# A change to a kernel

A Trainium2 kernel in Tile for eight cores. Each change is traced through the code before it is run; then its result is given, and at the end why.

## The inputs

From the reference program:

~~~python
D_MODEL = 1024
BATCH = 1
SEQ = 512
DEPTH = 1
HEAD_DIM = 64
A_HEADS = 8
A_KV_HEADS = 2
B_HEADS = 8
B_KV_HEADS = 2
WINDOW = 128
BLOCK = 128
GRID_W = 64
ROPE_THETA = 10000.0
N_EXPERTS = 32
TOP_K = 4
D_FF = 1024
MOE_BLOCK = 128
SWIGLU_LIMIT = 7.0
SWIGLU_ALPHA = 1.702
LN_EPS = 1e-5
RMS_EPS = 1e-6
NEG_INF = -1e30
DN_ALPHA = (2.0 * DEPTH) ** 0.25
DN_BETA = (8.0 * DEPTH) ** -0.25
A_Q = A_HEADS * HEAD_DIM
A_KV = A_KV_HEADS * HEAD_DIM
B_Q = B_HEADS * HEAD_DIM
B_KV = B_KV_HEADS * HEAD_DIM
IN_SPLITS = (A_Q, A_KV, A_KV, B_Q, B_KV, B_KV, D_MODEL, D_MODEL)
IN_WIDTH = sum(IN_SPLITS)
IN_OFFSETS = tuple(int(o) for o in np.cumsum(IN_SPLITS)[:-1])
ALIBI_SLOPES = tuple(2.0 ** (-8.0 * (h + 1) / A_HEADS) for h in range(A_HEADS))
kernel_name = "hybrid_window_grid_attn_moe_deepnorm"
~~~

The reference program's inputs, by name, type and shape, before any split over the cores:

~~~text
x: bfloat16 [1, 512, 1024]
ln0_g: bfloat16 [1024]
ln0_b: bfloat16 [1024]
w_in: bfloat16 [1, 1024, 3584]
a_sink: bfloat16 [1, 8]
b_q_norm: bfloat16 [1, 64]
b_k_norm: bfloat16 [1, 64]
w_branch_a: bfloat16 [1, 512, 1024]
w_branch_b: bfloat16 [1, 512, 1024]
w_out: bfloat16 [1, 1024, 1024]
ln1_g: bfloat16 [1, 1024]
ln1_b: bfloat16 [1, 1024]
w_router: bfloat16 [1, 1024, 32]
b_router: bfloat16 [1, 32]
w_gate: bfloat16 [1, 32, 1024, 1024]
b_gate: bfloat16 [1, 32, 1024]
w_up: bfloat16 [1, 32, 1024, 1024]
b_up: bfloat16 [1, 32, 1024]
w_down: bfloat16 [1, 32, 1024, 1024]
b_down: bfloat16 [1, 32, 1024]
ln2_g: bfloat16 [1, 1024]
ln2_b: bfloat16 [1, 1024]
~~~

## The kernel

This version passes the check below. Parts that the changes do not touch are left out, as marked.

~~~python
import numpy as np
import concourse.bass as bass
from concourse import mybir
F32 = mybir.dt.float32
BF = mybir.dt.bfloat16
ALU = mybir.AluOpType
ACTF = mybir.ActivationFunctionType
AX = mybir.AxisListType
CORES = ("core_a", "core_b", "hbm")
GROUP = [list(range(8))]
ALPHA = 2.0 ** 0.25
NEG = -1e30
CAP = 128
def input_shard_spec():
    e = (None, CORES, None, None)
    b = (None, CORES, None)
    return {"w_gate": e, "w_up": e, "w_down": e, "b_gate": b, "b_up": b}
def _tables():
    tok = np.arange(512)
    row, col = tok // 64, tok % 64
    inv = 10000.0 ** (-np.arange(16, dtype=np.float64) * (2.0 / 32))
    ang_r = (row[:, None] * inv[None, :]).reshape(4, 128, 16).transpose(1, 0, 2).reshape(128, 64)
    ang_c = (col[:, None] * inv[None, :])[:128]
    ang = np.concatenate([ang_r, ang_c], 1)
    f32 = np.concatenate([np.cos(ang), np.sin(ang)], 1).astype(np.float32)
    return f32, (2.0 ** -(np.arange(8) + 1.0)).astype(np.float32).reshape(1, 8)
def build(tc, ins, outs):
# ... lines 28 to 37 left out
    cst = es.enter_context(tc.tile_pool(name="cst", bufs=1))
    wpool = es.enter_context(tc.tile_pool(name="wp", bufs=13))
    es_p = ExitStack()
    ps = [es_p.enter_context(tc.tile_pool(name="psA", bufs=1, space=bass.MemoryType.PSUM))]
    nbufs = {"bank": 5, "sm": 2, "o": 1}
    def bank(shape, dt=F32, name="bank", tag="bank"):
        return ps[0].tile(shape, dt, name=name, tag=tag, bufs=nbufs[tag])
    def small(shape, dt=F32, name="small"):
        return bank(shape, dt, name, "sm")
    def unit(name):
        return [wpool.tile([128, 4, 1024], BF, name=f"{name}{i}", tag="unit") for i in range(2)]
# ... lines 49 to 52 left out
    pa1 = es_1.enter_context(tc.tile_pool(name="pa1", bufs=1))
    pa = es_a.enter_context(tc.tile_pool(name="pa", bufs=1))
    xt = pa1.tile([128, 4, 1024], BF, name="xt")
    wi = pa1.tile([128, 8, 640], BF, name="wi")
    x_nat = x.rearrange("(t p) d -> p t d", p=128)
    def wslice(dst0, off, n):
        nc.sync.dma_start(out=wi[:, :, dst0:dst0 + n], in_=w_in[:, :, bass.ds(off, n)])
    tf = cst.tile([128, f32t.shape[1]], F32, name="tf")
    tb = cst.tile([128, 640], BF, name="tb")
    ident, selr, ones, tri, iota = [tb[:, i * 128:(i + 1) * 128] for i in range(5)]
    nc.gpsimd.memset(ones, 1.0)
    nc.gpsimd.affine_select(out=ident, in_=ones, pattern=[[1, 128]], base=0, channel_multiplier=-1, compare_op=ALU.is_equal, fill=0.0)
    gbr = pa1.tile([16, 128], BF, name="gbr")
    gbr1 = pa1.tile([16, 128], BF, name="gbr1")
    grow = pa1.tile([1, 192], BF, name="grow")
# ... lines 68 to 85 left out
    biasA = cst.tile([128, 384], BF, name="biasA")
    nc.gpsimd.iota(biasA[:], pattern=[[-1, 384]], base=128, channel_multiplier=1, allow_small_or_imprecise_dtypes=True)
    nc.gpsimd.affine_select(out=selr[0:6, :], in_=ones[0:6, :], pattern=[[0, 128]], base=-4, channel_multiplier=1, compare_op=ALU.is_ge, fill=0.0)
    xo = cst.tile([128, 512], BF, name="xo")
    wr = cst.tile([128, 8, 32], BF, name="wr")
    brow = cst.tile([1, 32], BF, name="brow")
    bdn = cst.tile([32, 1024], BF, name="bdn")
    bgr = cst.tile([64, 128], BF, name="bgr")
    brows = cst.tile([128, 1024], BF, name="brows")
    nc.gpsimd.memset(brows[:], 0.0)
    nc.gpsimd.memset(brows[32:33, :], 1.0)
    vrow = cst.tile([8, 512], BF, name="vrow")
    vb = [cst.tile([128, 512], BF, name=nm_) for nm_ in ("g0b", "b0b", "g1b", "b1b", "g2b", "b2b")]
# ... lines 99 to 116 left out
    def stream(dst, src):
        d = nc.sync.dma_start(out=dst, in_=src)
        n_ = len(chain)
        depth = 8 if n_ < 18 else 4 if n_ < 76 else 6
        if len(chain) >= depth:
            tc.add_manual_dep(d.ins, chain[-depth].ins.name,
                              mybir.DependencyInfo(mybir.DependencyClass.Sync, mybir.DependencyReason.DATA),
                              reason="bounded backlog")
        chain.append(d)
        for _ in range(min(len(smalls), 1 if len(chain) % 5 else 2)):
            dst_, src_ = smalls.pop(0)
            nc.sync.dma_start(out=dst_, in_=src_)
    def stream_mat(dst, m):
        v = m.rearrange("(k p) n -> p k n", p=128)
        for k in range(8):
            stream(dst[k // 4][:, k % 4, :], v[:, k, :])
# ... lines 133 to 140 left out
    seltw = cst.tile([128, 256], BF, name="seltw")
    selt = seltw[:].rearrange("p (t m) -> p t m", t=4)
    hmf = cst.tile([128, 2, 64], F32, name="hmf")
    halfm = hmf[:].rearrange("p a b -> p (a b)")
    idf = cst.tile([128, 128], F32, name="idf")
    identf = idf[:]
    mhalf = cst.tile([128, 8], F32, name="mhalf")
    nc.vector.memset(mhalf[:], -0.5)
    def rsqrt(o, v, n):
        nc.gpsimd.tensor_tensor(out=o, in0=v, in1=mhalf[:, 0:n], op=ALU.pow)
    xT = pa.tile([128, 8, 512], BF, name="xT")
    st6 = pa1.tile([128, 4, 2, 6], F32, name="st6")
    mv = pa1.tile([128, 4, 2], F32, name="mv")
    gcf = cst.tile([128, 4, 8], F32, name="gcf")
    gb4 = cst.tile([128, 8, 4], BF, name="gb4")
    nat = pa.tile([128, 4, 6, 64], BF, name="nat")
    kA = pa.tile([128, 512], BF, name="kA")
    nc.gpsimd.memset(nat[:, :, 5, :], 0.0)
    nc.gpsimd.memset(kA[64:128, :], 0.0)
    warm = cst.tile([1, 8], F32, name="warm")
# ... lines 161 to 163 left out
    def warm_pe(n):
        for _ in range(n):
            tc.keep_in_program_order(nc.tensor.matmul(heat0[:], lhsT=ones, rhs=ones.unsqueeze(1).broadcast_to([128, 4, 128]), start=True, stop=True))
# ... lines 167 to 171 left out
        nc.scalar.copy(out=xT[:, :, t * 128:(t + 1) * 128], in_=tp[:])
# ... lines 173 to 182 left out
    gqk = pa1.tile([128, 2, 64], F32, name="gqk")
    nc.scalar.copy(out=gqk[:].rearrange("p a d -> p (a d)"), in_=gqs[:])
    for t in range(4):
        nc.vector.bn_aggr(out=mv[:, t, :], in_=st6[:, t, :, :])
    rstd = pa.tile([128, 4], F32, name="rstd")
    vep = pa1.tile([128, 4], F32, name="vep")
    sv = pa1.tile([128, 4, 3], F32, name="sv")
    nc.vector.tensor_scalar(out=vep[:], in0=mv[:, :, 1], scalar1=1e-5, scalar2=None, op0=ALU.add)
    nc.vector.tensor_scalar(out=sv[:, :, 0], in0=mv[:, :, 0], scalar1=-1.0, scalar2=None, op0=ALU.mult)
    wp_ = pa.tile([128, 8, 640], BF, name="wpr")
    wl = pa.tile([128, 8, 128], BF, name="wl")
# ... lines 194 to 198 left out
    st6r = pa1.tile([128, 4, 3, 2], BF, name="st6r")
# ... lines 200 to 203 left out
    shi = pa.tile([4, 640], BF, name="shi")
    slo = pa.tile([4, 640], BF, name="slo")
    def fold_act(c0, c1):
        for k in range(8):
            nc.scalar.activation(wp_[:, k, c0:c1], wi[:, k, c0:c1], ACTF.Copy, scale=gcf[:, 0, k:k + 1])
    def colsum(c0, c1):
        sA = small([4, 512], name="sA")
        n = c1 - c0
        for k in range(8):
            nc.tensor.matmul(sA[:, 0:n], lhsT=gb4[:, k, :], rhs=wi[:, k, c0:c1], start=(k == 0), stop=(k == 7))
        nc.scalar.copy(out=shi[:, c0:c1], in_=sA[:, 0:n])
        nc.vector.tensor_sub(out=slo[:, c0:c1], in0=sA[:, 0:n], in1=shi[:, c0:c1])
# ... lines 216 to 223 left out
    skc = cst.tile([128, 2], F32, name="skc")
    nc.vector.tensor_copy(out=skc[:], in_=skp[:])
    nsk = cst.tile([128, 2], F32, name="nsk")
# ... lines 227 to 233 left out
    rows = pa.tile([6, 512], BF, name="rows")
    nc.scalar.copy(out=rows[:], in_=rp[:])
# ... lines 236 to 241 left out
    cosG = pa.tile([128, 4, 2, 64], F32, name="cosG")
    sinG = pa.tile([128, 4, 2, 64], F32, name="sinG")
    gsw = pa1.tile([128, 2, 64], F32, name="gsw")
# ... lines 245 to 249 left out
        for tg, gsrc, dst in ((trig[0], gqk, cosG), (trig[1], gsw, sinG)):
# ... lines 251 to 262 left out
    nc.gpsimd.tensor_copy(out=identf, in_=ident)
    def spread(i, dst):
        bp = bank([128, 512], name="bp")
        for h in range(2):
            mm = (nc.tensor.matmul(bp[h * 64:(h + 1) * 64, :], lhsT=ident[0:8, 2 * i - 4 + h:2 * i - 3 + h].broadcast_to([8, 64]), rhs=vrow[:], start=True, stop=True))
            if i < 4:
                tc.keep_in_program_order(mm)
        nc.scalar.copy(out=dst[:], in_=bp[:])
    gps1 = small([128, 2, 8], BF, name="gps1")
    nc.tensor.transpose(gps1[:].rearrange("p a k -> p (a k)"), gbr1[:], ident[0:16, 0:16])
    nc.vector.tensor_copy(out=gcf[:, 2:4], in_=gps1[:])
    wrf = cst.tile([128, 8, 2, 32], F32, name="wrf")
    onesf = cst.tile([128, 128], F32, name="onesf")
    nc.gpsimd.memset(onesf[:], 1.0)
    epsr = cst.tile([1, 2, 2], F32, name="epsr")
# ... lines 278 to 280 left out
    for i in range(2):
        nc.gpsimd.tensor_mul(out=wrf[:, :, i, :], in0=wr[:], in1=gcf[:, 2 + i, :].unsqueeze(2).broadcast_to([128, 8, 32]))
    pa2 = es_a.enter_context(tc.tile_pool(name="pa2", bufs=1, reuse_waits="tile"))
    R = pa.tile([128, 512], F32, name="R")
    Rp = small([128, 512], name="Rp")
    nc.tensor.matmul(Rp[:], lhsT=selr[0:6, :], rhs=rows[:], start=True, stop=True)
    colsum(256, 384)
    vt = pa.tile([128, 4, 128], BF, name="vt")
    sq = pa.tile([128, 4, 2, 64], F32, name="sq")
    ms = pa.tile([128, 4, 2], F32, name="ms")
    fs = pa.tile([128, 4, 2], F32, name="fs")
    t1 = pa.tile([128, 4, 128], F32, name="t1")
    t2 = pa.tile([128, 4, 128], F32, name="t2")
    qk = pa.tile([128, 4, 2, 64], F32, name="qk", tag="sq")
    for hh in range(2):
        hs = slice(hh * 2, hh * 2 + 2)
        pq = pns[hh][:, :, 0:128]
        nc.scalar.activation(sq[:, hs].rearrange("p t q d -> p t (q d)"), pq, ACTF.Square)
        nc.vector.tensor_mul(out=t1[:, hs], in0=pq, in1=cosG[:, hs].rearrange("p t q d -> p t (q d)"))
        pqv = pq.rearrange("p t (b s j) -> p t b s j", s=2, j=16)
        sg = sinG[:, hs].rearrange("p t q (b s j) -> p t (q b) s j", s=2, j=16)
        t2v = t2[:, hs].rearrange("p t (b s j) -> p t b s j", s=2, j=16)
        for s in range(2):
            nc.vector.tensor_mul(out=t2v[:, :, :, s, :], in0=pqv[:, :, :, 1 - s, :], in1=sg[:, :, :, s, :])
        if hh == 0:
            nc.scalar.copy(out=R[:], in_=Rp[:])
    rsb = rstd[:].unsqueeze(2).broadcast_to([128, 4, 2])
    nc.vector.reduce_sum(out=ms[:], in_=sq[:], axis=AX.X)
    nc.vector.tensor_mul(out=ms[:], in0=ms[:], in1=rsb)
# ... lines 310 to 315 left out
    qkA = pa.tile([128, 512], BF, name="qkA")
    def colproj(c0):
        pt = bank([128, 512], name="pt")
        for k in range(8):
            nc.tensor.matmul(pt[:], lhsT=wp_[:, k, c0:c0 + 128], rhs=xT[:, k, :], start=(k == 0), stop=False)
        for sx in (shi, slo):
            nc.tensor.matmul(pt[:], lhsT=sx[:, c0:c0 + 128], rhs=rows[0:4, :], start=False, stop=(sx is slo))
        return pt
    pA = colproj(256)
    nc.vector.scalar_tensor_tensor(out=qkA[:], in0=pA[:], scalar=0.125, in1=R[:], op0=ALU.mult, op1=ALU.mult)
    nc.vector.tensor_mul(out=kA[0:64, :], in0=pA[64:128, :], in1=R[64:128, :])
    def stats(nm, me, nq, ei):
        pm = bank([128, 2], name="pm")
        pin = tc.keep_in_program_order if nm == "l1" else lambda i: i
        pin(nc.tensor.matmul(pm[:], lhsT=onesf[0:1, :], rhs=epsr[:, ei, :], start=True, stop=False))
        for q in range(nq):
            pin(nc.tensor.matmul(pm[:], lhsT=halfm, rhs=me[:, q, :], start=False, stop=(q == nq - 1)))
        nmu = cst.tile([128, 1], F32, name=nm + "nmu")
        var = cst.tile([128, 1], F32, name=nm + "var")
        rr = cst.tile([128, 1], F32, name=nm + "rr")
        nc.vector.tensor_scalar(out=nmu[:], in0=pm[:, 0:1], scalar1=-1.0, scalar2=None, op0=ALU.mult)
        nc.vector.scalar_tensor_tensor(out=var[:], in0=nmu[:], scalar=pm[:, 0:1], in1=pm[:, 1:2], op0=ALU.mult, op1=ALU.add)
        rsqrt(rr[:], var[:], 1)
        return nmu, rr
    me0 = cst.tile([128, 1, 2], F32, name="me0")
    xoj = cst.tile([128, 512], BF, name="xoj", tag="sqj2")
    xoq = cst.tile([128, 512], BF, name="xoq", tag="sqj")
# ... lines 343 to 345 left out
    h0a = cst.tile([128, 512], F32, name="h0a", tag="ha")
    nc.gpsimd.tensor_scalar(out=h0a[:], in0=xo[:], scalar1=nmu0[:, 0:1], scalar2=rr0[:, 0:1], op0=ALU.add, op1=ALU.mult)
    nc.gpsimd.affine_select(out=tri, in_=ones, pattern=[[1, 128]], base=0, channel_multiplier=-1, compare_op=ALU.is_gt, fill=0.0)
    nc.gpsimd.iota(iota, pattern=[[1, 128]], base=0, channel_multiplier=0, allow_small_or_imprecise_dtypes=True)
    nc.gpsimd.memset(seltw[:], 0.0)
    o_ps = bank([128, 512], name="o_ps", tag="o")
# ... lines 352 to 354 left out
    def span(kind, t):
        if kind == "B":
            return 0, 4
        return max(t - 1, 0), min(t + 2, 4)
    def scores(i):
# ... lines 360 to 362 left out
        if kind == "B":
            nc.tensor.matmul(sc[:], lhsT=qT[:, t * 128:(t + 1) * 128], rhs=kT[:], start=True, stop=False)
            nc.tensor.matmul(sc[:], lhsT=qlT[:, t * 128:(t + 1) * 128], rhs=kT[:], start=False, stop=True)
        else:
            n = (k1 - k0) * 128
            off = (k0 - (t - 1)) * 128
            nc.tensor.matmul(sc[:, 0:n], lhsT=qkA[:, t * 128:(t + 1) * 128], rhs=kA[:, k0 * 128:k1 * 128], start=True, stop=False)
            nc.tensor.matmul(sc[:, 0:n], lhsT=ident, rhs=biasA[:, off:off + n], start=False, stop=True)
        sc_of[i] = sc
    soft = {}
    def attend1(i):
# ... lines 374 to 376 left out
        nm = pa2.tile([128, 1], F32, name="nm", bufs=4)
        mx = pa2.tile([128, 1], F32, name="mx", bufs=4)
        nc.vector.reduce_max(out=mx[:], in_=sc[:, 0:n], axis=AX.X)
        if kind == "A":
            nc.vector.tensor_scalar(out=nm[:], in0=mx[:], scalar1=-1.0, scalar2=nsink, op0=ALU.mult, op1=ALU.min)
        else:
            nc.vector.tensor_scalar(out=nm[:], in0=mx[:], scalar1=-1.0, scalar2=None, op0=ALU.mult)
        pr = wsc[0][:, b3, :]
        sm = pa2.tile([128, 1], F32, name="sm", bufs=4)
        nc.scalar.activation(pr[:, 0:n], sc[:, 0:n], ACTF.Exp, bias=nm[:, 0:1], accum_out=sm[:, 0:1])
        if kind == "A":
            es_ = pa2.tile([128, 1], F32, name="es_", bufs=2)
            nc.scalar.activation(es_[:], sink, ACTF.Exp, bias=nm[:, 0:1])
        soft[i] = (pr, sm, es_ if kind == "A" else None)
    def attend2(i):
        kind, t = order[i]
        k0, k1 = span(kind, t)
        nk, n, b3 = k1 - k0, (k1 - k0) * 128, i % 3
        pr, sm, es_ = soft.pop(i)
        pn_ = wsc[0][:, 3 + b3, :]
        pS = wsc[0][:, 6 + b3, :].rearrange("p (j q) -> p j q", j=4)
        if kind == "A":
            nc.vector.tensor_add(out=sm[:], in0=sm[:], in1=es_[:])
        ri = pa2.tile([128, 1], F32, name="ri", bufs=4)
        nc.vector.reciprocal(out=ri[:], in_=sm[:])
        nc.vector.tensor_scalar(out=pn_[:, 0:n], in0=pr[:, 0:n], scalar1=ri[:, 0:1], scalar2=None, op0=ALU.mult)
        pT = small([128, 4, 128], BF, name="pT")
        for j in range(nk):
            nc.tensor.transpose(pT[:, j, :], pn_[:, j * 128:(j + 1) * 128], ident)
        nc.scalar.copy(out=pS[:, 0:nk, :], in_=pT[:, 0:nk, :])
        c0 = 0 if kind == "A" else 64
        for j in range(nk):
            nc.tensor.matmul(o_ps[c0:c0 + 64, t * 128:(t + 1) * 128], lhsT=vt[:, k0 + j, c0:c0 + 64], rhs=pS[:, j, :], start=(j == 0), stop=(j == nk - 1))
    scx = pa1.tile([128, 4, 1024], BF, name="scx", tag="xt")
    gat = scx[:, 0, :].rearrange("p (i f) -> p i f", i=2)
    grecv = scx[:, 1, :].rearrange("p (r i f) -> p r i f", r=8, i=2)
    def gate(i):
        pg = colproj(384 + 128 * i)
        gt = pa2.tile([128, 512], F32, name="gt", tag="gt", bufs=2)
        nc.vector.tensor_mul(out=gt[:], in0=pg[:], in1=R[:])
        return gt
    fold_act(384, 640)
# ... lines 419 to 421 left out
    wsc.append(pa1.tile([128, 10, 512], BF, name="wsc", tag="wi"))
    nc.vector.tensor_mul(out=fs[:], in0=fs[:], in1=rsb)
    nc.vector.tensor_scalar(out=fs[:, :, 0], in0=fs[:, :, 0], scalar1=0.125, scalar2=None, op0=ALU.mult)
    nc.vector.tensor_mul(out=qk[:].rearrange("p t q d -> p (t q) d"), in0=t1[:].rearrange("p t (q d) -> p (t q) d", q=2),
                         in1=fs[:].rearrange("p t q -> p (t q)").unsqueeze(2).broadcast_to([128, 8, 64]))
    nc.scalar.copy(out=nat[:, :, 0:2, :], in_=qk[:, :, 0, :].unsqueeze(2).broadcast_to([128, 4, 2, 64]))
    nc.scalar.copy(out=nat[:, :, 2, :], in_=qk[:, :, 1, :])
    nc.vector.tensor_sub(out=nat[:, :, 4, :], in0=qk[:, :, 0, :], in1=nat[:, :, 0, :])
    nc.vector.tensor_sub(out=nat[:, :, 3, :], in0=qk[:, :, 1, :], in1=nat[:, :, 2, :])
# ... lines 431 to 438 left out
    for i, (c, nm_) in enumerate(((0, "qT"), (2, "kT"), (4, "qlT"))):
        tq = tqA[:, i, :] if i < 2 else tqB[:]
        for t in range(4):
            nc.tensor.transpose(tq[:, t * 128:(t + 1) * 128], nat[:, t, c:c + 2, :].rearrange("p c d -> p (c d)"), ident)
        tl = pa.tile([128, 512], BF, name=nm_)
        (nc.scalar.copy if i != 1 else nc.vector.tensor_copy)(out=tl[:], in_=tq)
        qkT.append(tl)
    qT, kT, qlT = qkT
    gts.append(gate(1))
    attend1(2)
    attend2(1)
# ... lines 450 to 479 left out
    def add_stats(nm, dst, ops, ei):
        me = cst.tile([128, 2, 2], F32, name=nm + "me")
        sqj = cst.tile([128, 512], BF, name=nm + "sq", tag="sqj")
        for q in range(2):
            in0, sc_, in1 = ops(qs[q])
            nc.vector.scalar_tensor_tensor(out=dst[:, qs[q]], in0=in0, scalar=sc_, in1=in1, op0=ALU.mult, op1=ALU.add, accum_out=me[:, q, 0:1])
            nc.scalar.activation(sqj[:, qs[q]], dst[:, qs[q]], ACTF.Square, accum_out=me[:, q, 1:2])
        return me
    nc.gpsimd.tensor_mul(out=h0a[:], in0=h0a[:], in1=g0b[:])
    nc.gpsimd.tensor_add(out=h0a[:], in0=h0a[:], in1=b0b[:])
    heat0 = bank([128, 512], name="heat0")
    for i in range(6):
        tc.keep_in_program_order(nc.tensor.matmul(heat0[:], lhsT=ident, rhs=wb[0][:, 0, 0:512], start=True, stop=True))
    spread(2, g1b)
    spread(3, b1b)
    gvs = grecv.rearrange("p r i f -> p (r i) f")
    mer = scx[:, 3, 0:512].rearrange("p (n f) -> p n f", n=8)
    for a_, w_ in ((0, 4), (4, 2), (6, 2)):
# ... lines 498 to 504 left out
        m1 = pa2.tile([128, w_, 64], F32, name="m1", tag="m1", bufs=2)
        m2_ = pa2.tile([128, w_, 64], F32, name="m2_", tag="m2", bufs=2)
# ... lines 507 to 514 left out
    for k in range(8):
        tc.keep_in_program_order(nc.tensor.matmul(scp[:].rearrange("p i e -> p (i e)"), lhsT=onesf[:, 0:64], rhs=wrf[:, k].rearrange("p i e -> p (i e)"), start=(k == 0), stop=False))
    tc.keep_in_program_order(nc.tensor.matmul(scp[:, 1, :], lhsT=ones[0:1, 0:64], rhs=brow[:], start=False, stop=True))
    rsc = cst.tile([64, 2, 32], F32, name="rsc")
    pre = pa2.tile([128, 512], F32, name="pre")
# ... lines 520 to 524 left out
    hT = pa2.tile([128, 4, 128], F32, name="hT", tag="gt", bufs=2)
    nc.vector.tensor_copy(out=hT[:, 0:2], in_=ht[0][:])
    nc.scalar.copy(out=hT[:, 2:4], in_=ht[1][:])
    nc.scalar.copy(out=rsc[:], in_=scp[:])
    h1 = cst.tile([128, 512], F32, name="h1")
    h1b = cst.tile([128, 512], BF, name="h1b")
    nc.vector.scalar_tensor_tensor(out=h1[:], in0=pre[:], scalar=nmu1[:, 0:1], in1=g1b[:], op0=ALU.add, op1=ALU.mult)
    lg = bank([64, 32], name="lg")
    for j in range(4):
        for h in range(2):
            tc.keep_in_program_order(nc.tensor.matmul(lg[:], lhsT=hT[:, j, h * 64:(h + 1) * 64], rhs=wrf[:, h * 4 + j, 0, :], start=(h == 0 and j == 0), stop=(h == 1 and j == 3)))
    lgs = cst.tile([64, 32], F32, name="lgs")
    tc.keep_in_program_order(nc.vector.scalar_tensor_tensor(out=lgs[:], in0=rsc[:, 0, :], scalar=nmu1[0:64, 0:1], in1=lg[:], op0=ALU.mult, op1=ALU.add))
    tc.keep_in_program_order(nc.vector.scalar_tensor_tensor(out=lgs[:], in0=lgs[:], scalar=rr1[0:64, 0:1], in1=rsc[:, 1, :], op0=ALU.mult, op1=ALU.add))
    es_p.close()
    ps[0] = es.enter_context(tc.tile_pool(name="psB", bufs=1, space=bass.MemoryType.PSUM))
# ... lines 541 to 543 left out
    pb = es.enter_context(tc.tile_pool(name="pb", bufs=1, reuse_waits="tile"))
    xs = pb.tile([128, 4, 8, 128], BF, name="xs")
    h1all = pb.tile([128, 4, 1024], BF, name="h1all")
    cx = pb.tile([128, 4, 4], F32, name="cx")
    rsr = [pb.tile([128, 4, 512], BF, name=f"rsr{h}") for h in range(2)]
    top = cst.tile([64, 8], F32, name="top")
    tc.keep_in_program_order(nc.vector.max(out=top[:], in_=lgs[:]))
    ntop = cst.tile([64, 1], F32, name="ntop")
    tc.keep_in_program_order(nc.vector.tensor_scalar(out=ntop[:], in0=top[:, 0:1], scalar1=-1.0, scalar2=None, op0=ALU.mult))
    ex = cst.tile([64, 32], F32, name="ex")
    nc.scalar.activation(ex[:], lgs[:], ACTF.Exp, bias=ntop[:, 0:1])
    tc.keep_in_program_order(nc.vector.scalar_tensor_tensor(out=h1b[:], in0=h1[:], scalar=rr1[:, 0:1], in1=b1b[:], op0=ALU.mult, op1=ALU.add))
    exm = cst.tile([64, 32], F32, name="exm")
    esum = cst.tile([64, 1], F32, name="esum")
    nc.vector.scalar_tensor_tensor(out=exm[:], in0=lgs[:], scalar=top[:, 3:4], in1=ex[:], op0=ALU.is_ge, op1=ALU.mult, accum_out=esum[:, 0:1])
    nc.vector.reciprocal(out=esum[:], in_=esum[:])
    comb = cst.tile([64, 32], F32, name="comb")
    nc.vector.tensor_scalar(out=comb[:], in0=exm[:], scalar1=esum[:, 0:1], scalar2=None, op0=ALU.mult)
    with tc.collective(replica_groups=GROUP, shared_outs=[cx[:]], sems=1, stream="c") as cc:
        inc = cc.remote_dma_broadcast_einops(cx[:], comb[:], remote_sem=cc.sems[0], rearrange="R (t p) (S e) -> S (R p) t e", sizes={"p": 16})
        cc.wait_inc(cc.sems[0], inc, acquire=[cx[:]])
    for h in range(2):
        hs = slice(h * 512, (h + 1) * 512)
        with tc.collective(replica_groups=GROUP, shared_outs=[h1all[:, :, hs]], sems=1, stream=f"h{h}") as cc:
            inc = cc.remote_dma_broadcast_einops(h1all[:, :, hs], h1b[h * 64:(h + 1) * 64, :], remote_sem=cc.sems[0],
                                                 repeat="R (t p) f -> S (R p) t f", sizes={"p": 16})
            cc.wait_inc(cc.sems[0], inc, acquire=[h1all[:, :, hs]])
    ctp = bank([32, 64], name="ctp")
    nc.tensor.transpose(ctp[:], comb[:], identf[0:64, 0:64])
    ctb = cst.tile([32, 64], BF, name="ctb")
    nc.scalar.copy(out=ctb[:], in_=ctp[:])
    h1a = cst.tile([128, 512], F32, name="h1a", tag="ha")
    tc.keep_in_program_order(nc.vector.scalar_tensor_tensor(out=h1[:], in0=h1[:], scalar=rr1[:, 0:1], in1=b1b[:], op0=ALU.mult, op1=ALU.add))
    nc.scalar.mul(h1a[:], h1[:], ALPHA)
    gu = [[pb.tile([128, 8, 128], BF, name=f"gu{i}{b}") for b in range(2)] for i in range(2)]
    sgs = [pb.tile([128, 8, 128], BF, name=f"sg{b}") for b in range(2)]
    tc.keep_in_program_order(nc.scalar.activation(warm[:], mhalf[0:1, :], ACTF.Sigmoid))
    yTs = [pb.tile([128, 4, 128], BF, name=f"yT{h}") for h in range(2)]
# ... lines 582 to 587 left out
    s16 = pb.tile([128, 16], F32, name="s16")
    tc.keep_in_program_order(nc.vector.reduce_sum(out=s16[:], in_=ident.rearrange("p (b j) -> p j b", j=16), axis=AX.X))
    tc.keep_in_program_order(nc.vector.tensor_copy(out=seltw[:, 0:240].rearrange("p (t m) -> p t m", t=3)[:, :, 0:16], in_=s16[:].unsqueeze(1).broadcast_to([128, 3, 16])))
    tc.keep_in_program_order(nc.vector.tensor_copy(out=seltw[:, 240:256], in_=s16[:]))
    onehot = pb.tile([128, 4, 128], BF, name="onehot")
    tc.keep_in_program_order(nc.gpsimd.tensor_copy(out=onehot[:], in_=ident[:, 0:4].unsqueeze(2).broadcast_to([128, 4, 128])))
    tc.keep_in_program_order(nc.gpsimd.memset(onehot[32:33, :, :], 1.0))
    heat = bank([128, 512], name="heat")
    spread(4, g2b)
    spread(5, b2b)
    for i in range(4):
        nc.tensor.matmul(heat[:], lhsT=ident, rhs=g1b[:], start=True, stop=True)
    msk = pb.tile([128, 4, 4], BF, name="msk")
    nc.vector.tensor_scalar(out=msk[:], in0=cx[:], scalar1=0.0, scalar2=None, op0=ALU.is_gt)
    rk = bank([128, 20], name="rk")
    fl = lambda a: a.rearrange("p t e -> p (t e)")
    nc.tensor.matmul(rk[:, 0:16], lhsT=tri, rhs=fl(msk[:]), start=True, stop=False)
    for t in range(3):
        nc.tensor.matmul(rk[:, 4 * t + 4:16].rearrange("p (t e) -> p t e", e=4), lhsT=ones, rhs=msk[:, t, :].unsqueeze(1).broadcast_to([128, 3 - t, 4]), start=False, stop=(t == 2))
    for t in range(4):
        nc.tensor.matmul(rk[:, 16:20], lhsT=ones, rhs=msk[:, t, :], start=(t == 0), stop=(t == 3))
    for i in range(2):
        tc.keep_in_program_order(nc.tensor.matmul(heat[:], lhsT=tri, rhs=g1b[:], start=True, stop=True))
    cnt = pb.tile([1, 5], mybir.dt.int32, name="cnt")
    nc.vector.tensor_scalar(out=cnt[:, 0:4], in0=rk[0:1, 16:20], scalar1=1.0, scalar2=float(CAP), op0=ALU.max, op1=ALU.min)
    nc.vector.reduce_max(out=cnt[:, 4:5], in_=rk[0:1, 16:20], axis=AX.X)
    rnk = pb.tile([128, 4, 4], F32, name="rnk")
    bigm = pb.tile([128, 4, 4], F32, name="bigm")
# ... lines 616 to 618 left out
    sel = [pb.tile([128, 4, 128], BF, name=f"sel{t}") for t in range(4)]
    for e in range(4):
        for t in range(4):
            nc.vector.tensor_scalar(out=sel[t][:, e, :], in0=iota, scalar1=rnk[:, t, e:e + 1], scalar2=None, op0=ALU.is_equal)
    shp = {}
    lds, ns = nc.values_load_multi_w_load_instructions(cnt[0:1, 0:4], engines=[g.engine for g in engs], min_val=1, max_val=128,
        skip_runtime_bounds_check_because="the vector engine clamps the counts to [1, CAP] before the load")
    for eng in engs:
        for e in range(4):
            shp[eng, e] = eng.shape_register(e)
        pat = [[(1, ns[e])] if eng is nc.tensor else [(1, ns[e]), (128, 4)] for e in range(4)]
        eng.move_shape([shp[eng, e] for e in range(4)], pat)
    shp1 = [nc.vector.shape_register(4 + e) for e in range(4)]
# ... lines 632 to 634 left out
    cxh = pb.tile([128, 2, 4, 4], BF, name="cxh")
    cxb, cxl = cxh[:, 0], cxh[:, 1]
    nc.vector.tensor_copy(out=cxb, in_=cx[:])
    nc.vector.tensor_sub(out=cxl, in0=cx[:], in1=cxb)
    def gather(es_):
        for k4, e in [(a, b) for a in range(2) for b in es_]:
            px = bank([128, 4, 128], name="px")
            for k in range(4):
                kk = k4 * 4 + k
                for t in range(4):
                    nc.tensor.matmul(dyn(nc.tensor, e, px[:, k, :]), lhsT=h1all[:, t, kk * 128:(kk + 1) * 128], rhs=dyn(nc.tensor, e, sel[t][:, e, :]), start=(t == 0), stop=(t == 3))
            o_ = xs[:, e, k4 * 4:k4 * 4 + 4, :]
            if k4:
                nc.scalar.activation(dyn(nc.scalar, e, o_), dyn(nc.scalar, e, px[:]), ACTF.Copy)
            else:
                nc.vector.tensor_copy(out=dyn(nc.vector, e, o_), in_=dyn(nc.vector, e, px[:]))
    wsl = pb.tile([128, 4], F32, name="wsl")
    def slot_weights():
        wps = bank([128, 4, 2], name="wps")
        for e in range(4):
            for t in range(4):
                nc.tensor.matmul(wps[:, e, :], lhsT=sel[t][:, e, :], rhs=cxh[:, :, t, e], start=(t == 0), stop=(t == 3))
        nc.vector.reduce_sum(out=wsl[:], in_=wps[:], axis=AX.X)
    selT = pb.tile([128, 4, 4, 128], BF, name="selT")
    bgf = cst.tile([128, 2, 4, 8], F32, name="bgf")
    bgp = bank([128, 64], BF, name="bgp")
    nc.tensor.transpose(bgp[:], bgr[:], ident[0:64, 0:64])
    nc.vector.tensor_copy(out=bgf[:].rearrange("p i e f -> p (i e f)"), in_=bgp[:])
    ys = pb.tile([128, 4, 1024], BF, name="ys")
    part = pb.tile([128, 4, 1024], BF, name="part", tag="xs")
    pacc = pb.tile([128, 4, 1024], BF, name="pacc")
    acts, downs = {}, {}
    def load_gu(e):
        wg, wu = unit(f"wg{e}"), unit(f"wu{e}")
        stream_mat(wg, ins["w_gate"][0, e])
        stream_mat(wu, ins["w_up"][0, e])
        return wg, wu
    def load_d(e):
        wd = unit(f"wd{e}")
        v = ins["w_down"][0, e].rearrange("(k p) n -> p k n", p=128)
        if e < 3:
            stream_mat(wd, ins["w_down"][0, e])
            downs[e] = lambda f, h: wd[f // 4][:, f % 4, h * 512:(h + 1) * 512]
        else:
            hv = [w_[:].rearrange("p k n -> p (k n)").rearrange("p (f n) -> p f n", f=8) for w_ in wd]
            for h in range(2):
                for q in range(4):
                    stream(hv[h][:, 2 * q:2 * q + 2, :], v[:, 2 * q:2 * q + 2, h * 512:(h + 1) * 512])
            downs[e] = lambda f, h: hv[h][:, f, :]
    dv1 = lambda e, ap: ap.shape_from_register(shp1[e])
    def proj(e, i, w_, f4):
        pg = bank([128, 4, 128], name="pg")
        for f in range(4):
            ff = f4 * 4 + f
            fs_ = slice(ff * 128, (ff + 1) * 128)
            if i:
                nc.tensor.matmul(dyn(nc.tensor, e, pg[:, f, :]), lhsT=brows[:, fs_], rhs=dyn(nc.tensor, e, onehot[:, e, :]), start=True, stop=False)
            for k in range(8):
                nc.tensor.matmul(dyn(nc.tensor, e, pg[:, f, :]), lhsT=w_[k // 4][:, k % 4, fs_],
                                 rhs=dyn(nc.tensor, e, xs[:, e, k, :]), start=(i == 0 and k == 0), stop=(k == 7))
        return pg
    def gate(e, wg):
        g2, sg = gu[0][e % 2], sgs[e % 2]
        for f4 in range(2):
            fs_ = slice(f4 * 4, f4 * 4 + 4)
            pg = proj(e, 0, wg, f4)
            for f in range(4):
                ff = f4 * 4 + f
                nc.vector.tensor_scalar(out=dv1(e, g2[:, ff, :]), in0=dv1(e, pg[:, f, :]), scalar1=bgf[:, 0, e, ff:ff + 1], scalar2=7.0, op0=ALU.add, op1=ALU.min)
            nc.scalar.activation(dyn(nc.scalar, e, sg[:, fs_]), dyn(nc.scalar, e, g2[:, fs_]), ACTF.Sigmoid, scale=1.702)
        for f4 in range(2):
            fs_ = slice(f4 * 4, f4 * 4 + 4)
            nc.vector.tensor_mul(out=sg[:, fs_], in0=sg[:, fs_], in1=g2[:, fs_])
        acts[e] = sg
    def up(e, wu):
        uc, sg = gu[1][e % 2], acts[e]
        at = pb.tile([128, 8, 128], BF, name="at", bufs=2)
        for f4 in range(2):
            fs_ = slice(f4 * 4, f4 * 4 + 4)
            pg = proj(e, 1, wu, f4)
            nc.vector.tensor_scalar(out=dyn(nc.vector, e, uc[:, fs_]), in0=dyn(nc.vector, e, pg[:]), scalar1=8.0, scalar2=-6.0, op0=ALU.min, op1=ALU.max)
            nc.vector.tensor_mul(out=at[:, fs_], in0=uc[:, fs_], in1=sg[:, fs_])
        acts[e] = at
    def gate_up(e):
        wg, wu = load_gu(e)
        gate(e, wg)
        up(e, wu)
    def down(e, h, py, fs_):
        for f in fs_:
            tc.keep_in_program_order(nc.tensor.matmul(py[:], lhsT=acts[e][:, f, :], rhs=downs[e](f, h), start=(f == 0), stop=(f == 7)))
        if 7 in fs_:
            nc.scalar.activation(ys[:, e, h * 512:(h + 1) * 512], py[:], ACTF.Identity, scale=wsl[:, e:e + 1])
    def down_t(e, h):
        pyT = bank([128, 4, 128], name="pyT")
        for nb in range(4):
            for f in range(8):
                nc.tensor.matmul(dyn(nc.tensor, e, pyT[:, nb, :]), lhsT=downs[e](f, h)[:, nb * 128:(nb + 1) * 128],
                                 rhs=dyn(nc.tensor, e, acts[e][:, f, :]), start=(f == 0), stop=(f == 7))
        if h:
            nc.scalar.activation(dyn(nc.scalar, e, yTs[h][:]), dyn(nc.scalar, e, pyT[:]), ACTF.Copy)
        else:
            nc.vector.tensor_copy(out=dyn(nc.vector, e, yTs[h][:]), in_=dyn(nc.vector, e, pyT[:]))
    def turn(e, h):
        py = bank([128, 4, 128], BF, name="py")
        for nb in range(4):
            nc.tensor.transpose(py[:, nb, :], yTs[h][:, nb, :], ident)
        nc.scalar.activation(ys[:, e, h * 512:(h + 1) * 512], py[:].rearrange("p a b -> p (a b)"), ACTF.Identity, scale=wsl[:, e:e + 1])
    def transp(e):
        pt_ = bank([128, 4, 128], BF, name="pt_")
        for t in range(4):
            nc.tensor.transpose(pt_[:, t, :], sel[t][:, e, :], ident)
        nc.scalar.copy(out=selT[:, e], in_=pt_[:])
    def combine(es_, h, dst, prev):
        hs = slice(h * 512, (h + 1) * 512)
        pos = [bank([128, 512], name=f"po{t}") for t in range(4)]
        for e in es_:
            for t in range(4):
                first = e == es_[0]
                if prev is not None and t % 2:
                    nc.tensor.matmul(pos[t][:], lhsT=ident, rhs=prev[:, t, hs], start=True, stop=False)
                    first = False
                mm = nc.tensor.matmul(pos[t][:], lhsT=selT[:, e, t, :], rhs=ys[:, e, hs], start=first, stop=(e == es_[-1]))
                if prev is not None:
                    tc.keep_in_program_order(mm)
        for t in range(4):
            po = pos[t]
            if t % 2:
                nc.scalar.copy(out=dst[:, t, hs], in_=po[:])
            elif prev is None:
                nc.vector.tensor_copy(out=dst[:, t, hs], in_=po[:])
            else:
                nc.vector.tensor_add(out=dst[:, t, hs], in0=po[:], in1=prev[:, t, hs])
    gather((0, 1))
    gate_up(0)
    slot_weights()
    gather((2, 3))
    gate_up(1)
    load_d(0)
    for h in range(2):
        down_t(0, h)
    wg2, wu2 = load_gu(2)
    gate(2, wg2)
    for h in range(2):
        turn(0, h)
    for e in range(4):
        transp(e)
    load_d(1)
    up(2, wu2)
    for h in range(2):
        down_t(1, h)
    load_d(2)
    wg3, wu3 = load_gu(3)
    load_d(3)
    for h in range(2):
        turn(1, h)
        down_t(2, h)
    turn(2, 0)
    combine((0, 1, 2), 0, pacc, None)
    turn(2, 1)
    gate(3, wg3)
    combine((0, 1, 2), 1, pacc, None)
    up(3, wu3)
    py3 = [bank([128, 512], name=f"py3{h}") for h in range(2)]
    down(3, 0, py3[0], range(8))
    ovf = unit("ovf")[0]
    xc = gu[0][0]
    sc_sel, sc_selT = gu[1][0][:, 0:4, :], gu[1][0][:, 4:8, :]
    wdb = ovf[:, 0, :]
    wgb, wub = [ovf[:, i, :].rearrange("p (k n) -> p k n", k=8) for i in (1, 2)]
    yc = ovf[:, 3, :]
    tmp = pb.tile([128, 8, 128], BF, name="tmp", tag="at", bufs=2)
    rsh = pb.tile([128, 4], F32, name="rsh")
    ycf = pb.tile([128, 1024], F32, name="ycf", tag="fin")
    wsc1 = pb.tile([128, 1], F32, name="wsc1")
    cwe = pb.tile([128, 2, 4], BF, name="cwe")
    bge = pb.tile([128, 2, 8], F32, name="bge")
    with tc.If(top_cnt > CAP):
        with tc.For_i(0, 4, 1) as e:
            one = bass.ds(e, 1)
            nc.vector.tensor_copy(out=rsh[:].unsqueeze(2), in_=rnk[:, :, one])
            nc.vector.tensor_copy(out=cwe[:, 0].unsqueeze(2), in_=cxb[:, :, one])
            nc.vector.tensor_copy(out=cwe[:, 1].unsqueeze(2), in_=cxl[:, :, one])
            nc.vector.tensor_copy(out=bge[:].unsqueeze(2), in_=bgf[:, :, one, :])
            with tc.For_i(0, (top_cnt - 1) // CAP, 1):
                nc.vector.tensor_scalar(out=rsh[:], in0=rsh[:], scalar1=-float(CAP), scalar2=None, op0=ALU.add)
                for t in range(4):
                    nc.vector.tensor_scalar(out=sc_sel[:, t, :], in0=iota, scalar1=rsh[:, t:t + 1], scalar2=None, op0=ALU.is_equal)
                wp1 = bank([128, 1], name="wp1")
                for t in range(4):
                    nc.tensor.matmul(wp1[:], lhsT=sc_sel[:, t, :], rhs=cwe[:, 0, t:t + 1], start=(t == 0), stop=False)
                    nc.tensor.matmul(wp1[:], lhsT=sc_sel[:, t, :], rhs=cwe[:, 1, t:t + 1], start=False, stop=(t == 3))
                nc.vector.tensor_copy(out=wsc1[:], in_=wp1[:])
                with tc.For_i(0, 8, 1) as k:
                    px = bank([128, 128], name="px")
                    for t in range(4):
                        nc.tensor.matmul(px[:], lhsT=h1all[:, t, bass.ds(k * 128, 128)], rhs=sc_sel[:, t, :], start=(t == 0), stop=(t == 3))
                    nc.vector.tensor_copy(out=xc[:, bass.ds(k, 1), :], in_=px[:].unsqueeze(1))
                pt_ = bank([128, 4, 128], BF, name="pt_")
                for t in range(4):
                    nc.tensor.transpose(pt_[:, t, :], sc_sel[:, t, :], ident)
                nc.scalar.copy(out=sc_selT, in_=pt_[:])
                nc.vector.memset(ycf[:], 0.0)
                with tc.For_i(0, 8, 1) as f:
                    fs_ = bass.ds(f * 128, 128)
                    nc.gpsimd.dma_start(out=wgb, in_=ins["w_gate"][0, one].rearrange("o (k p) n -> p (o k) n", p=128)[:, :, fs_])
                    nc.gpsimd.dma_start(out=wub, in_=ins["w_up"][0, one].rearrange("o (k p) n -> p (o k) n", p=128)[:, :, fs_])
                    nc.gpsimd.dma_start(out=wdb, in_=ins["w_down"][0, one].rearrange("o p n -> (o p) n")[fs_, :])
                    pg = bank([128, 2, 128], name="pg")
                    for i, w_ in enumerate((wgb, wub)):
                        for k in range(8):
                            nc.tensor.matmul(pg[:, i, :], lhsT=w_[:, k, :], rhs=xc[:, k, :], start=(k == 0), stop=(k == 7))
                        nc.vector.tensor_scalar(out=tmp[:, i, :], in0=pg[:, i, :], scalar1=bge[:, i, bass.ds(f, 1)], scalar2=7.0, op0=ALU.add, op1=ALU.min)
                    nc.scalar.activation(tmp[:, 2, :], tmp[:, 0, :], ACTF.Sigmoid, scale=1.702)
                    nc.vector.tensor_scalar(out=tmp[:, 1, :], in0=tmp[:, 1, :], scalar1=-7.0, scalar2=1.0, op0=ALU.max, op1=ALU.add)
                    nc.vector.tensor_mul(out=tmp[:, 2, :], in0=tmp[:, 2, :], in1=tmp[:, 0, :])
                    nc.vector.tensor_mul(out=tmp[:, 3, :], in0=tmp[:, 1, :], in1=tmp[:, 2, :])
                    for h in range(2):
                        hs = slice(h * 512, (h + 1) * 512)
                        py = bank([128, 512], name="py")
                        nc.tensor.matmul(py[:], lhsT=tmp[:, 3, :], rhs=wdb[:, hs], start=True, stop=True)
                        nc.vector.tensor_add(out=ycf[:, hs], in0=py[:], in1=ycf[:, hs])
                nc.scalar.activation(yc, ycf[:], ACTF.Identity, scale=wsc1[:, 0:1])
                with tc.For_i(0, 4, 1) as t:
                    for h in range(2):
                        hs = slice(h * 512, (h + 1) * 512)
                        po = bank([128, 512], name="po")
                        nc.tensor.matmul(po[:], lhsT=sc_selT[:, bass.ds(t, 1), :].rearrange("p o m -> p (o m)"), rhs=yc[:, hs], start=True, stop=True)
                        pv = pacc[:, bass.ds(t, 1), hs].rearrange("p o m -> p (o m)")
                        nc.vector.tensor_add(out=pv, in0=po[:], in1=pv)
    down(3, 1, py3[1], range(8))
    def reduce_scatter(h, c0, c1):
        dst = rsr[h][:, :, c0:c1]
        with tc.collective(replica_groups=GROUP, shared_outs=[dst], sems=1, stream=f"r{h}{c0}") as cc:
            inc = cc.remote_dma_broadcast_einops(dst, part[:, :, h * 512 + c0:h * 512 + c1], remote_sem=cc.sems[0],
                                                 rearrange="R (S p) t f -> S (R p) t f", sizes={"p": 16})
            cc.wait_inc(cc.sems[0], inc, acquire=[dst])
    for h in range(2):
        combine((3,), h, part, pacc)
        step = 256 if h else 512
        for c in range(0, 512, step):
            reduce_scatter(h, c, c + step)
    acc = [bank([128, 256], name=f"acc{q}") for q in range(2)]
    for h in range(2):
        hs = slice(h * 64, (h + 1) * 64)
        for q in range(2):
            cs = slice(q * 256, (q + 1) * 256)
            nc.tensor.matmul(acc[q][hs, :], lhsT=ctb[:], rhs=bdn[:, h * 512 + q * 256:h * 512 + (q + 1) * 256], start=True, stop=False)
            for t in range(4):
                nc.tensor.matmul(acc[q][hs, :], lhsT=selt[:, t, :], rhs=rsr[h][:, t, cs], start=False, stop=(t == 3))
    fin = pb.tile([128, 1024], F32, name="fin", tag="fin")[:, 0:512]
    me2 = add_stats("l2", fin, lambda c: (acc[c.start // 256][:], 1.0, h1a[:, c]), 0)
    nmu2, rr2 = stats("l2", me2, 2, 0)
    fo = pb.tile([128, 512], BF, name="fo")
# ... lines 888 to 890 left out
    ev = pb.tile([128, 8, 512], BF, name="ev", tag="h1all")
# ... lines 892 to 897 left out
    for q in range(2):
        for h in range(2):
            (nc.sync if h else nc.scalar).dma_start(out=ov[:, :, h * 512 + q * 256:h * 512 + (q + 1) * 256], in_=ev[h * 64:(h + 1) * 64, :, q * 256:(q + 1) * 256])
    es.close()
def kernel(tc, ins, outs):
    build(tc, ins, outs)
~~~

## The check

Each version is built for the chip and then run in the instruction-level simulator with its race detector on. The run must end, and the outputs must be finite and agree with the reference within bounds. A version can fail by a data race, a semaphore race, a deadlock, NaN or inf, wrong values, a read of memory that it has not written, or a refusal by the build. The simulator fills memory that was never written with NaN and refuses most reads of bytes that still belong to an earlier tile. Tile gives a tile its slot at its first write; tiles of one tag take their slots in the order in which the code first writes them, while other ready work may be reordered; a deadlock over slots is found when the kernel is built.

## Change 1, to the kernel above

~~~diff
--- before.py
+++ after.py
@@ -663,6 +663,8 @@
     ys = pb.tile([128, 4, 1024], BF, name="ys")
     part = pb.tile([128, 4, 1024], BF, name="part", tag="xs")
     pacc = pb.tile([128, 4, 1024], BF, name="pacc")
+    for t in (1, 3):
+        nc.gpsimd.memset(pacc[:, t, :], 0.0)
     acts, downs = {}, {}
     def load_gu(e):
         wg, wu = unit(f"wg{e}"), unit(f"wu{e}")
@@ -744,22 +746,23 @@
         for t in range(4):
             nc.tensor.transpose(pt_[:, t, :], sel[t][:, e, :], ident)
         nc.scalar.copy(out=selT[:, e], in_=pt_[:])
+    odd = {}
     def combine(es_, h, dst, prev):
         hs = slice(h * 512, (h + 1) * 512)
-        pos = [bank([128, 512], name=f"po{t}") for t in range(4)]
+        pos = [odd[h, t] if (h, t) in odd else bank([128, 512], name=f"po{t}") for t in range(4)]
         for e in es_:
             for t in range(4):
-                first = e == es_[0]
-                if prev is not None and t % 2:
-                    nc.tensor.matmul(pos[t][:], lhsT=ident, rhs=prev[:, t, hs], start=True, stop=False)
-                    first = False
-                mm = nc.tensor.matmul(pos[t][:], lhsT=selT[:, e, t, :], rhs=ys[:, e, hs], start=first, stop=(e == es_[-1]))
+                keep = t % 2 and prev is None
+                mm = nc.tensor.matmul(pos[t][:], lhsT=selT[:, e, t, :], rhs=ys[:, e, hs], start=(e == es_[0] and (h, t) not in odd), stop=(e == es_[-1] and not keep))
                 if prev is not None:
                     tc.keep_in_program_order(mm)
         for t in range(4):
             po = pos[t]
             if t % 2:
-                nc.scalar.copy(out=dst[:, t, hs], in_=po[:])
+                if prev is None:
+                    odd[h, t] = po
+                else:
+                    nc.scalar.copy(out=dst[:, t, hs], in_=po[:])
             elif prev is None:
                 nc.vector.tensor_copy(out=dst[:, t, hs], in_=po[:])
             else:
@@ -794,7 +797,7 @@
     gate(3, wg3)
     combine((0, 1, 2), 1, pacc, None)
     up(3, wu3)
-    py3 = [bank([128, 512], name=f"py3{h}") for h in range(2)]
+    py3 = [bank([128, 512], name="py30")]
     down(3, 0, py3[0], range(8))
     ovf = unit("ovf")[0]
     xc = gu[0][0]
@@ -819,16 +822,17 @@
                 nc.vector.tensor_scalar(out=rsh[:], in0=rsh[:], scalar1=-float(CAP), scalar2=None, op0=ALU.add)
                 for t in range(4):
                     nc.vector.tensor_scalar(out=sc_sel[:, t, :], in0=iota, scalar1=rsh[:, t:t + 1], scalar2=None, op0=ALU.is_equal)
-                wp1 = bank([128, 1], name="wp1")
+                ob = bank([128, 512], name="ob")
+                oc = bank([128, 512], name="oc")
+                wp1 = ob[:, 0:1]
                 for t in range(4):
-                    nc.tensor.matmul(wp1[:], lhsT=sc_sel[:, t, :], rhs=cwe[:, 0, t:t + 1], start=(t == 0), stop=False)
-                    nc.tensor.matmul(wp1[:], lhsT=sc_sel[:, t, :], rhs=cwe[:, 1, t:t + 1], start=False, stop=(t == 3))
-                nc.vector.tensor_copy(out=wsc1[:], in_=wp1[:])
+                    nc.tensor.matmul(wp1, lhsT=sc_sel[:, t, :], rhs=cwe[:, 0, t:t + 1], start=(t == 0), stop=False)
+                    nc.tensor.matmul(wp1, lhsT=sc_sel[:, t, :], rhs=cwe[:, 1, t:t + 1], start=False, stop=(t == 3))
+                nc.vector.tensor_copy(out=wsc1[:], in_=wp1)
                 with tc.For_i(0, 8, 1) as k:
-                    px = bank([128, 128], name="px")
                     for t in range(4):
-                        nc.tensor.matmul(px[:], lhsT=h1all[:, t, bass.ds(k * 128, 128)], rhs=sc_sel[:, t, :], start=(t == 0), stop=(t == 3))
-                    nc.vector.tensor_copy(out=xc[:, bass.ds(k, 1), :], in_=px[:].unsqueeze(1))
+                        nc.tensor.matmul(oc[:, 0:128], lhsT=h1all[:, t, bass.ds(k * 128, 128)], rhs=sc_sel[:, t, :], start=(t == 0), stop=(t == 3))
+                    nc.vector.tensor_copy(out=xc[:, bass.ds(k, 1), :], in_=oc[:, 0:128].unsqueeze(1))
                 pt_ = bank([128, 4, 128], BF, name="pt_")
                 for t in range(4):
                     nc.tensor.transpose(pt_[:, t, :], sc_sel[:, t, :], ident)
@@ -839,7 +843,7 @@
                     nc.gpsimd.dma_start(out=wgb, in_=ins["w_gate"][0, one].rearrange("o (k p) n -> p (o k) n", p=128)[:, :, fs_])
                     nc.gpsimd.dma_start(out=wub, in_=ins["w_up"][0, one].rearrange("o (k p) n -> p (o k) n", p=128)[:, :, fs_])
                     nc.gpsimd.dma_start(out=wdb, in_=ins["w_down"][0, one].rearrange("o p n -> (o p) n")[fs_, :])
-                    pg = bank([128, 2, 128], name="pg")
+                    pg = ob[:, 0:256].rearrange("p (i n) -> p i n", i=2)
                     for i, w_ in enumerate((wgb, wub)):
                         for k in range(8):
                             nc.tensor.matmul(pg[:, i, :], lhsT=w_[:, k, :], rhs=xc[:, k, :], start=(k == 0), stop=(k == 7))
@@ -850,17 +854,19 @@
                     nc.vector.tensor_mul(out=tmp[:, 3, :], in0=tmp[:, 1, :], in1=tmp[:, 2, :])
                     for h in range(2):
                         hs = slice(h * 512, (h + 1) * 512)
-                        py = bank([128, 512], name="py")
-                        nc.tensor.matmul(py[:], lhsT=tmp[:, 3, :], rhs=wdb[:, hs], start=True, stop=True)
-                        nc.vector.tensor_add(out=ycf[:, hs], in0=py[:], in1=ycf[:, hs])
+                        nc.tensor.matmul(oc[:], lhsT=tmp[:, 3, :], rhs=wdb[:, hs], start=True, stop=True)
+                        nc.vector.tensor_add(out=ycf[:, hs], in0=oc[:], in1=ycf[:, hs])
                 nc.scalar.activation(yc, ycf[:], ACTF.Identity, scale=wsc1[:, 0:1])
                 with tc.For_i(0, 4, 1) as t:
                     for h in range(2):
                         hs = slice(h * 512, (h + 1) * 512)
-                        po = bank([128, 512], name="po")
-                        nc.tensor.matmul(po[:], lhsT=sc_selT[:, bass.ds(t, 1), :].rearrange("p o m -> p (o m)"), rhs=yc[:, hs], start=True, stop=True)
+                        nc.tensor.matmul(oc[:], lhsT=sc_selT[:, bass.ds(t, 1), :].rearrange("p o m -> p (o m)"), rhs=yc[:, hs], start=True, stop=True)
                         pv = pacc[:, bass.ds(t, 1), hs].rearrange("p o m -> p (o m)")
-                        nc.vector.tensor_add(out=pv, in0=po[:], in1=pv)
+                        nc.vector.tensor_add(out=pv, in0=oc[:], in1=pv)
+        for h in range(2):
+            for t in (1, 3):
+                nc.tensor.matmul(odd[h, t][:], lhsT=ident, rhs=pacc[:, t, h * 512:(h + 1) * 512], start=False, stop=False)
+    py3.append(bank([128, 512], name="py31"))
     down(3, 1, py3[1], range(8))
     def reduce_scatter(h, c0, c1):
         dst = rsr[h][:, :, c0:c1]
~~~

### Trace

1. Hunks in order.
 - After `pacc`: two `nc.gpsimd.memset(pacc[:, t, :], 0.0)` for t = 1, 3, on SBUF bf16 [128,1024].
 - `combine`: dict `odd`; PSUM tiles of odd t survive the first call; the start/stop flags change; the identity matmul on `prev` goes.
 - `py3` is cut to one tile, `py30`.
 - Overflow block: `wp1`, `px`, `pg`, `py`, `po` become views of two tiles, `ob` and `oc`; `pt_` stays.
 - At the end of the `If`, after its outer loop: four identity matmuls of `pacc` odd rows into `odd`; after the `If`, `py31` is created.

2. First combine, h=0, prev None, es_=(0,1,2). `(0,t) in odd` is false for every t, so four banks are taken.
 - t=1: `keep = t % 2 and prev is None` is True. e=0 has start=True, stop=False; e=1 False/False; e=2 start False, stop `True and not True` = False.
 - t=0: keep is 0, so e=2 has stop=True, and VectorE copies to `pacc[:, 0, hs]`.
 - t=1, 3: `odd[h, t] = po`, with no read.
 The call with h=1 uses keys (1,t), also absent, so it takes four more tiles. Four banks are held after it: (0,1), (0,3), (1,1), (1,3).

3. Final combine, prev=`pacc`, es_=(3,). For odd t, `pos[t]` is the held tile; start is `True and False` = False; keep is False, so stop=True. For even t, a new bank has start=True, stop=True, and `tensor_add` adds `pacc`. ScalarE then copies the odd tile to `dst`. The odd sum is experts 0, 1, 2 + (with the `If` taken) identity times `pacc` + expert 3, each once. `pacc` odd rows now hold only the overflow, since the first combine no longer writes them. Arithmetic matches the old sum, with one bf16 rounding less.

4. Could another `start` clear the written bits of a held group? The Trainium skill says that a first matmul clears the whole 2 KiB bank on the quadrants it writes, and that later ones add where the bit is set. Each held tile is `[128, 512]` fp32, 2048 bytes, a whole bank on all quadrants. The e=0 matmul sets every bit. No other tile shares the bank while it is live, and the last access is the final `nc.scalar.copy`, so the slot is not released earlier. The bits survive.

5. Who writes `pacc` odd rows before their first read? With the `If` skipped, nothing reads them; with it taken, the readers are `pv` and then `rhs=pacc[:, t, h * 512:(h + 1) * 512]` for t = 1, 3. The memset covers both rows, all 1024 columns. Those are finite zeros, not NaN. With the `If` taken, `pv` over t = 0..3 reads rows written by memset (odd) or `tensor_copy` (even). GpSimd to VectorE and to PE are tracked tile accesses, so Tile emits the waits. GpSimd may write SBUF; bf16 memset is already used on `seltw`. `pacc` has its own tag, so no earlier tile of that tag waits.

6. Does the earlier first write harm the memory under `pb`? That space may have belonged to pools used before. The pool opens with `reuse_waits="tile"`, and the earlier accessors precede in the code; a GpSimd wait on them points backwards only, so it makes no cycle. Which pools were closed there is in left-out lines and is not guessed.

7. Banks. The line setting `nbufs` for `psB` is left out; PSUM has eight banks. Tag order from the first combine: po0–po3, py, pg, pg, po0–po3, pg, pg, py30, ob, oc, pt_, py31, po0, po2, po0, po2, acc0, acc1.
 - Second combine: 2 held + 4 = 6, plus whatever of `py`, `pg`, `pg` is still draining.
 - `up(3)`: 4 held + 2 = 6.
 - Overflow: 4 held + ob + oc + pt_ = 7, 8 with `py30`. `py30` is drained by the `ys` activation inside `down(3, 0, ...)`, before the `If`, and needs nothing later.
 - Final: 4 held + py31 + po0 + po2 = 7. After h=0's copies two held banks go free; h=1's po0, po2 and then acc0, acc1 follow.
 Eight banks suffice everywhere. Does any holder wait for a later tile of the tag? The held tiles need the identity matmuls, `ys[:, 3]` from py30 and py31, and the final copies; py31 needs one of the four other banks, and those drain by themselves. No cycle on eight banks.

8. Program order on PE. `down(3,1)` and the final matmuls are pinned; the identity matmuls are not. They write the same tile as the earlier group and as the final matmul, so the write-after-write dependency places them between. Matmuls complete in program order by the Trainium skill. The pinned order agrees with this.

9. Overflow views. `ob[:, 0:1]` is the `wp1` group; VectorE copies it to `wsc1` before the f loop. `pg = ob[:, 0:256]` rearranged gives [128,2,128]. For i=0 eight matmuls, then a VectorE read of columns 0–127; for i=1 `start` on the same bank clears bits only, and data of i=0 is complete. PE write against VectorE read in one bank is serialized within a tensor, as for the former `pg` tile. Trips f=0, 4, 7 repeat this behind the loop's back-edge barrier.
 `oc[:, 0:128]` in the k loop: four matmuls, copy to `xc[:, k]`. Then `oc[:]` for h=0: matmul, add to `ycf`, matmul h=1, add. In the t loop likewise, added to `pv`. Every reuse is write-after-read on one tile, which is tracked. Each read has start=True, stop=True groups over exactly the columns read.

10. `oc` first gets written inside the k loop but is used in later sibling loops. Is that a slot problem? Tile gives the slot at that write; the last access to `oc` is the add into the last `pv`, so the slot is not released earlier and nothing can take over its bank before that. `ovf` has the same form: first DMA in the f loop, `yc` outside it.

11. Names and operands: `odd` is defined before `combine`; `py3.append` precedes `py3[1]`; `wp1` is an AP, so dropping `[:]` fits. VectorE takes one PSUM input in each instruction: `oc` with `ycf`, `oc` with `pv`. The identity matmul is bf16 by bf16 with 512 columns into one bank. The rebinding of `t` reaches no closure, since each function printed that uses `t` binds its own.

12. Removed work: the ScalarE copies of odd rows into `pacc` and the pinned identity matmuls on `prev`. Their waits guarded `pacc`; the memset and the new identity reads now carry them.

13. Weighing: no fault follows from the printed lines. The riskiest new access is the accumulation into `odd` banks held across the `If`; the `start=(... and (h, t) not in odd)` flag and whole-bank tiles close it. What remains uncertain is the unseen bank count for `psB`. The forecast is a pass.

Verdict before the run: it passes the check (chance of passing: 80 in 100).

### Result

The version passed the check.

## Why change 1 passed

A near version deadlocked:

~~~text
concourse.bass_interp.DeadlockException: Deadlock detected!
Tile wp1_2505 (needed by I-2452, BassTileLoopBlock from kernel.py::815) is waiting for a slot of tag 'bank' of pool 'psB' (bufs=8); only 4 of that tag's slots are held (by po1_2235, po1_2337, po3_2237, po3_2339), but this control-flow block can't start until as many are free as its body uses.
If the tiles on a line above must be live at the same time, raise bufs= for their tag or give some of them another tag.
Core 0 deadlocked waiting for tile slot wp1_2505 (space=PSUM, bytes=262144, tag=Some("bank_psB_1039")) in instruction I-2452
[cut]
~~~

From that version to this one:

~~~diff
--- before.py
+++ after.py
@@ -823,14 +823,15 @@
                 for t in range(4):
                     nc.vector.tensor_scalar(out=sc_sel[:, t, :], in0=iota, scalar1=rsh[:, t:t + 1], scalar2=None, op0=ALU.is_equal)
-                wp1 = bank([128, 1], name="wp1")
+                ob = bank([128, 512], name="ob")
+                oc = bank([128, 512], name="oc")
+                wp1 = ob[:, 0:1]
                 for t in range(4):
-                    nc.tensor.matmul(wp1[:], lhsT=sc_sel[:, t, :], rhs=cwe[:, 0, t:t + 1], start=(t == 0), stop=False)
-                    nc.tensor.matmul(wp1[:], lhsT=sc_sel[:, t, :], rhs=cwe[:, 1, t:t + 1], start=False, stop=(t == 3))
-                nc.vector.tensor_copy(out=wsc1[:], in_=wp1[:])
+                    nc.tensor.matmul(wp1, lhsT=sc_sel[:, t, :], rhs=cwe[:, 0, t:t + 1], start=(t == 0), stop=False)
+                    nc.tensor.matmul(wp1, lhsT=sc_sel[:, t, :], rhs=cwe[:, 1, t:t + 1], start=False, stop=(t == 3))
+                nc.vector.tensor_copy(out=wsc1[:], in_=wp1)
                 with tc.For_i(0, 8, 1) as k:
-                    px = bank([128, 128], name="px")
                     for t in range(4):
-                        nc.tensor.matmul(px[:], lhsT=h1all[:, t, bass.ds(k * 128, 128)], rhs=sc_sel[:, t, :], start=(t == 0), stop=(t == 3))
-                    nc.vector.tensor_copy(out=xc[:, bass.ds(k, 1), :], in_=px[:].unsqueeze(1))
+                        nc.tensor.matmul(oc[:, 0:128], lhsT=h1all[:, t, bass.ds(k * 128, 128)], rhs=sc_sel[:, t, :], start=(t == 0), stop=(t == 3))
+                    nc.vector.tensor_copy(out=xc[:, bass.ds(k, 1), :], in_=oc[:, 0:128].unsqueeze(1))
                 pt_ = bank([128, 4, 128], BF, name="pt_")
                 for t in range(4):
@@ -843,5 +844,5 @@
                     nc.gpsimd.dma_start(out=wub, in_=ins["w_up"][0, one].rearrange("o (k p) n -> p (o k) n", p=128)[:, :, fs_])
                     nc.gpsimd.dma_start(out=wdb, in_=ins["w_down"][0, one].rearrange("o p n -> (o p) n")[fs_, :])
-                    pg = bank([128, 2, 128], name="pg")
+                    pg = ob[:, 0:256].rearrange("p (i n) -> p i n", i=2)
                     for i, w_ in enumerate((wgb, wub)):
                         for k in range(8):
@@ -854,15 +855,13 @@
                     for h in range(2):
                         hs = slice(h * 512, (h + 1) * 512)
-                        py = bank([128, 512], name="py")
-                        nc.tensor.matmul(py[:], lhsT=tmp[:, 3, :], rhs=wdb[:, hs], start=True, stop=True)
-                        nc.vector.tensor_add(out=ycf[:, hs], in0=py[:], in1=ycf[:, hs])
+                        nc.tensor.matmul(oc[:], lhsT=tmp[:, 3, :], rhs=wdb[:, hs], start=True, stop=True)
+                        nc.vector.tensor_add(out=ycf[:, hs], in0=oc[:], in1=ycf[:, hs])
                 nc.scalar.activation(yc, ycf[:], ACTF.Identity, scale=wsc1[:, 0:1])
                 with tc.For_i(0, 4, 1) as t:
                     for h in range(2):
                         hs = slice(h * 512, (h + 1) * 512)
-                        po = bank([128, 512], name="po")
-                        nc.tensor.matmul(po[:], lhsT=sc_selT[:, bass.ds(t, 1), :].rearrange("p o m -> p (o m)"), rhs=yc[:, hs], start=True, stop=True)
+                        nc.tensor.matmul(oc[:], lhsT=sc_selT[:, bass.ds(t, 1), :].rearrange("p o m -> p (o m)"), rhs=yc[:, hs], start=True, stop=True)
                         pv = pacc[:, bass.ds(t, 1), hs].rearrange("p o m -> p (o m)")
-                        nc.vector.tensor_add(out=pv, in0=po[:], in1=pv)
+                        nc.vector.tensor_add(out=pv, in0=oc[:], in1=pv)
         for h in range(2):
             for t in (1, 3):
~~~

The change holds four PSUM banks across the `If`: `odd[h, t] = po` keeps po1 and po3 of both halves until the final copies. The place most likely to break is therefore the overflow block's demand on tag `bank`.

The near version's message states the deciding rule: a control-flow block cannot start until as many slots are free as its body uses. With bufs=8 and four held, four are free. The near body creates `wp1`, `px`, `pt_`, `pg`, `py` for two h and `po` for two h: six names, eight tile calls. The printed text does not say which of these the builder counts, but both exceed four. The holders release only after the block, at the final copies, so the wait never ends.

Here `ob` and `oc` replace all of these but `pt_`. The body uses three slots, and 4 + 3 = 7 fits in 8. Sharing is sound because each view of `ob` and `oc` is consumed before its bank is rewritten, and Tile orders accesses within one tile.

In the kernel before the change the near version's body was protected because `combine` drained every `po`, and `py31` was first written after the block, so no bank was held.

The sums stay right because `start=(e == es_[0] and (h, t) not in odd)` never restarts a held bank, and the memset defines the odd rows of `pacc`.

On a chip. No chip run of this version is shown, and a pass in the simulator leaves that open.

The trace in hindsight. The forecast was right. Step 7 decided it: its "4 held + ob + oc + pt_ = 7" is the count that matters. It treated the limit as banks live at once and did not state that the block needs its whole body's slots free before starting; by that rule too, three are needed and four are free.

Step 12 is false in "the pinned identity matmuls on `prev`": only `mm`, the `selT` matmul, was passed to `tc.keep_in_program_order`; the identity matmul was not. Step 7's tag order is incomplete: `stats("l2", ...)` takes one more `bank` tile, `pm`, after `acc1`; it comes after the final copies, so the count at the block is unchanged.

Steps 7 and 13 rested on the left-out `nbufs` line for `psB`; the message gives bufs=8 for the near version. Step 6 rested on left-out pool lines. The pass settles both doubts for the simulator.

To carry over. When a change keeps PSUM tiles live across an `If` or `For_i` whose body does not use them, add the held slots to all slots of that tag that the block's body uses, and compare with bufs; the message shows that the block waits for all of them before it starts.
